# Two-sequence encoder layer: differential attention, memory attention, gated convolution, layer norm

A Trainium2 kernel in Tile, and a series of changes to it. Each change is traced through the code, then its result is given.

The kernel normalises two sequences, projects them, runs differential attention over four heads, attention over a memory and a gated convolution, then applies the output projection, the residual and a last layer norm. Each fp32 operand of the projections and of the attention products is split into a high and a low F32R part, and TensorE adds the products in PSUM. `run` issues one of twenty attention jobs (run 0 to run 19) while `fillers` supplies projection matmuls between its steps; the earlier jobs' `turn` and `av` calls follow in later runs, and the last ones in the closing loop, among the output-projection matmuls. A Python clock, `fl`, decides where in the code order the `after` and `extra` work is issued, and `tc.manual_schedule()` keeps that order on each engine's queue. Tiles share a fixed number of slots per tag, and a tile's first write waits until an earlier holder's readers are done.

## The inputs

The reference program's inputs, by name, type and shape:

~~~text
x_prompt: float32 [1, 1024, 1024]
x_sample: float32 [1, 1024, 1024]
mem_prompt: float32 [1, 256, 1024]
mem_sample: float32 [1, 256, 1024]
in_ln_g: float32 [1024]
in_ln_b: float32 [1024]
w_in: float32 [1, 1024, 3584]
w_mem_kv: float32 [1, 1024, 512]
lam_q1: float32 [1, 64]
lam_k1: float32 [1, 64]
lam_q2: float32 [1, 64]
lam_k2: float32 [1, 64]
subln_g: float32 [1, 128]
conv_w: float32 [1, 3, 256]
w_o: float32 [1, 1024, 1024]
ln_g: float32 [1, 1024]
ln_b: float32 [1, 1024]
~~~

## The kernel

This version passes the check below.

~~~python
import heapq
import math
from contextlib import ExitStack
import numpy as np
import concourse.bass as bass
import concourse.tile as tile
from concourse import mybir
from concourse.masks import make_identity
from concourse._compat import with_exitstack
F32 = mybir.dt.float32
F32R = mybir.dt.float32r
AF = mybir.ActivationFunctionType
ALU = mybir.AluOpType
AX = mybir.AxisListType
PSUM = bass.MemoryType.PSUM
DRAM = bass.MemoryType.DRAM
P = 128
D = 1024
S = 1024
HS = 512
KB = D // P
H = 4
DH = 64
NMEM = 256
ROT = 16
THETA = 500000.0
ALPHA = 2.0 ** 0.25
EPS = 1e-5
LAM_INIT = 0.8 - 0.6 * math.exp(0.0)
QSCALE = DH ** -0.5
Q0, K0, V0, G0 = 0, 512, 1024, 1536
CB, CC, CH, CG = 2048, 2304, 2560, 2816
QM, GM = 3072, 3328
MKV = 3584
X1, X2, X3 = 3000, 4200, 6200
PD = 1000
T0, T1 = 2500, 17000
N0, G1 = 14500, 2000
XL, Y1 = 24000, 3500
P2 = 2000
WS = 2500, 5000
W0, W1 = 2500, 1500
LAG = 2200
FD = 800
RD = 2500
MD = 800
XB = 2600
SETS = (("Q", 4), ("K", 4), ("V", 4), ("G", 4), ("CB", 2), ("CC", 2), ("CH", 2), ("CG", 2),
        ("QM", 2), ("GM", 2), ("MK", 2), ("MV", 2))
TILE = {}
for _n, _c in SETS:
    for _j in range(_c):
        TILE[_n, _j] = len(TILE)
NT = len(TILE)
SWAP = list(range(8, 16)) + list(range(8)) + list(range(16, 32))
MEMORDER = (0, 2, 1, 3)
def rope_tables():
    inv = (np.float32(THETA) ** (-np.arange(0, ROT, 2, dtype=np.float32) / np.float32(ROT))).astype(np.float32)
    ang = np.arange(S, dtype=np.float32)[:, None] * inv[None, :]
    cos, sin = np.cos(ang).astype(np.float32).T, np.sin(ang).astype(np.float32).T
    out = np.zeros((P, 2, S), np.float32)
    out[:, 0] = 1.0
    for r in (0, DH):
        out[r:r + 8, 0], out[r + 8:r + 16, 0] = cos, cos
        out[r:r + 8, 1], out[r + 8:r + 16, 1] = -sin, sin
    return out
class Flow:
    def __init__(self):
        self.t, self.n, self.due = 0.0, 0, []
    def pe(self, ns):
        self.t += ns
        while self.due and self.due[0][0] <= self.t:
            heapq.heappop(self.due)[2]()
    def after(self, ns, fn):
        done = []
        def once():
            if not done:
                done.append(True)
                fn()
        self.n += 1
        heapq.heappush(self.due, (self.t + ns, self.n, once))
        return once
    def flush(self):
        while self.due:
            self.t = max(self.t, self.due[0][0])
            heapq.heappop(self.due)[2]()
@with_exitstack
def encoder(ctx, tc, x0, x1, xt0, xt1, memt, wt, wo, cols, lam4, rope, ln_rows, y0, y1):
    nc = tc.nc
    X, XT, Y = (x0, x1), (xt0, xt1), (y0, y1)
    fl = Flow()
    after = fl.after
    ctx.enter_context(tc.manual_schedule())
    pool = ctx.enter_context(tc.tile_pool(name="sb", bufs=1))
    dram = ctx.enter_context(tc.tile_pool(name="dr", bufs=1, space=DRAM))
    psS = ctx.enter_context(tc.tile_pool(name="psS", bufs=2, space=PSUM))
    psF = ctx.enter_context(tc.tile_pool(name="psF", bufs=1, space=PSUM))
    psX = ctx.enter_context(tc.tile_pool(name="psX", bufs=1, space=PSUM))
    psO = ctx.enter_context(tc.tile_pool(name="psO", bufs=1, space=PSUM))
    BUFS = dict(wraw=2, wh=2, wl=2, kh=2, kl=2, qh=3, ql=3, vh=2, vl=2, e0=8, ev=5, gt=2, og=2, r0=4, small=16)
    def sb(shape, dt, tag, name):
        return pool.tile(shape, dt, tag=tag, name=name, bufs=BUFS.get(tag, 1))
    def bank(shape, name):
        return psX.tile(shape, F32, tag="x", name=name)
    dma = nc.sync.dma_start
    V, G, A, T = nc.vector, nc.gpsimd, nc.scalar, nc.tensor
    def hi_of(out, x, scale=1.0):
        G.tensor_scalar(out, x, scale, 1.0, op0=ALU.mult, op1=ALU.mult)
    def lo_of(out, x, hi, eng=None):
        (eng or V).tensor_tensor(out, x, hi.bitcast(F32), op=ALU.subtract)
    def flat(t, offset, ap):
        return bass.AP(tensor=t.tensor, offset=t.offset + offset, ap=ap)
    const = {}
    def constants():
        ident = const["ident"] = pool.tile([P, P], F32, name="ident")
        make_identity(nc, ident)
        ones = const["ones"] = pool.tile([P, 1], F32, name="ones")
        G.memset(ones, 1.0)
        mhalf = const["mhalf"] = pool.tile([P, 8], F32, name="mhalf")
        G.memset(mhalf, -0.5)
        ccol = const["ccol"] = pool.tile([P, 32], F32, name="ccol")
        dma(ccol, cols)
        lamt = const["lamt"] = sb([P, 4, DH], F32, "gt", "lamt")
        dma(lamt, flat(lam4, 0, [[0, P], [DH, 4], [1, DH]]))
        const["rope"] = pool.tile([P, 2, S], F32, name="ropet")
    def small_constants():
        ccol, lamt = const["ccol"], const["lamt"]
        gain = const["gain"] = pool.tile([P, 1], F32, name="gain")
        V.tensor_scalar(gain, ccol[:, 22:23], 0.5 * (1.0 - LAM_INIT), None, op0=ALU.mult)
        cwh = const["cwh"] = pool.tile([P, 2, 3], F32, name="cwh")
        V.tensor_scalar(cwh, ccol[:, 16:22].rearrange("p (j k) -> p j k", j=2), 0.5, None, op0=ALU.mult)
        lpr = sb([P, 2, DH], F32, "sq", "lpr")
        V.tensor_tensor(lpr[:, 0], lamt[:, 0], lamt[:, 1], op=ALU.mult)
        V.tensor_tensor(lpr[:, 1], lamt[:, 2], lamt[:, 3], op=ALU.mult)
        ls = pool.tile([P, 2], F32, name="ls")
        V.reduce_sum(ls, lpr, axis=AX.X)
        le = pool.tile([P, 2], F32, name="le")
        A.activation(le, ls, AF.Exp)
        lam = pool.tile([P, 1], F32, name="lam")
        V.tensor_scalar(lam, le[:, 0:1], le[:, 1:2], LAM_INIT, op0=ALU.subtract, op1=ALU.add)
        lamneg = const["lamneg"] = pool.tile([P, 1], F32, name="lamneg")
        V.tensor_scalar(lamneg, lam, -1.0, None, op0=ALU.mult)
    def dt_(shape, name):
        return dram.tile(shape, F32, name=name)
    g_d = [dt_([H, P, S], f"gate{g}") for g in range(2)]
    gm_d = [dt_([2, P, S], f"gm{g}") for g in range(2)]
    km_d = dt_([2, P, 2 * NMEM], "km")
    vm_d = dt_([4, P, NMEM], "vm")
    mix_d = [[dt_([KB, P, HS], f"mix{g}_{i}") for i in range(2)] for g in range(2)]
    st_d = [dt_([2, S], f"stat{g}") for g in range(2)]
    stats = [pool.tile([P, 2, 8], F32, name=f"st{g}") for g in range(2)]
    hT, W = {}, {}
    def new_hT(half):
        for k in range(KB):
            for n in "hl":
                hT[n, k, half] = sb([P, HS], F32R, f"{n}{k}_{half}", f"hT{n}{k}_{half}")
    def row_stats(g, t, xt):
        st = stats[g]
        bs = sb([P, 2, 6], F32, "small", "bs")
        for j in range(2):
            V.bn_stats(bs[:, j, :], xt[:, j * HS:(j + 1) * HS])
        mv = sb([P, 2], F32, "small", "mv")
        V.bn_aggr(mv, bs)
        nm = sb([P, 2], F32, "small", "nm")
        V.tensor_scalar(nm[:, 0:1], mv[:, 0:1], -1.0, None, op0=ALU.mult)
        V.tensor_scalar(nm[:, 1:2], mv[:, 1:2], EPS, None, op0=ALU.add)
        def finish():
            G.tensor_tensor(st[:, 1, t:t + 1], nm[:, 1:2], const["mhalf"][:, 0:1], op=ALU.pow)
            G.tensor_tensor(st[:, 0, t:t + 1], nm[:, 0:1], st[:, 1, t:t + 1], op=ALU.mult)
        after(PD, finish)
    xs = []
    def load_x(t):
        xs.append(sb([P, D], F32, ("kh", "kh", "kl", "kl", "vh", "vh", "vl", "vl")[t], "x"))
        dma(xs[t], X[0][t * P:(t + 1) * P, :])
    def norm_tile(t):
        st = stats[0]
        A.activation(xs[t], xs[t], AF.Identity, bias=st[:, 0, t:t + 1], scale=st[:, 1, t:t + 1])
    def norm_transpose(half, kb):
        gcol, bcol = const["ccol"][:, 0:8], const["ccol"][:, 8:16]
        pt = psS.tile([P, S], F32, tag="s", name="pt")[:, 0:HS]
        for i in range(4):
            T.transpose(pt[:, i * P:(i + 1) * P], xs[4 * half + i][:, kb * P:(kb + 1) * P], const["ident"])
        hf = sb([P, HS], F32, "ev", "hf")
        A.activation(hf, pt, AF.Identity, bias=bcol[:, kb:kb + 1], scale=gcol[:, kb:kb + 1])
        hi_of(hT["h", kb, half], hf)
        lo_of(hT["l", kb, half], hf, hT["h", kb, half])
        fl.pe(440)
    def keep_stats(g):
        def turn():
            pw = bank([16, P], "pst")
            T.transpose(pw, stats[g].rearrange("p i t -> p (i t)"), const["ident"])
            rw = sb([16, P], F32, "ev", "strw")
            A.activation(rw, pw, AF.Copy)
            fl.pe(110)
            after(800, lambda: dma(st_d[g].rearrange("i (t c) -> (i t) c", c=P), rw))
        extra.append((fl.t, turn))
    def stats_step(t):
        x = sb([P, D], F32, "cu" if t % 2 else "cy", "xs")
        dma(x, X[1][t * P:(t + 1) * P, :])
        def run():
            row_stats(1, t, x)
            if t == 7:
                after(3000, lambda: keep_stats(1))
        after(5000, run)
    def norm_rows(g, half, gap, tag, tag2, times, xs=None):
        gcol, bcol = const["ccol"][:, 0:8], const["ccol"][:, 8:16]
        rows = sb([P, 2, HS], F32, tag, "strow")
        dma(rows, flat(st_d[g], half * HS, [[0, P], [S, 2], [1, HS]]))
        shifts = sb([P, 2, HS], F32, tag2, "shifts")
        c = slice(half * HS, half * HS + HS)
        def step(kb):
            if xs:
                x = xs[kb // 2][:, kb % 2]
            else:
                x = sb([P, HS], F32, "ev", "xt")
                dma(x, XT[g][kb * P:(kb + 1) * P, c])
            hi, lo = hT["h", kb, half], hT["l", kb, half]
            gk, bk, shift = gcol[:, kb:kb + 1], bcol[:, kb:kb + 1], shifts[:, kb % 2]
            after(times[0], lambda: A.activation(shift, rows[:, 0], AF.Identity, bias=bk, scale=gk))
            after(times[0], lambda: V.scalar_tensor_tensor(x, x, gk, rows[:, 1], op0=ALU.mult, op1=ALU.mult))
            def close():
                if g:
                    G.tensor_tensor(x, x, shift, op=ALU.add)
                    hi_of(hi, x)
                else:
                    V.tensor_tensor(x, x, shift, op=ALU.add)
                    A.activation(hi, x, AF.Copy)
            after(times[1], close)
            after(times[2], lambda: lo_of(lo, x, hi))
        for kb in range(KB):
            after(kb * gap, lambda kb=kb: step(kb))
    raws, split = {}, {}
    def weights_load(key, c=slice(0, D)):
        if key not in raws:
            raws[key] = sb([P, D], F32, "wraw", "wraw")
        elif c.start == 0:
            return
        dma(raws[key][:, c], wt[TILE[key]][:, c])
    def weights_split(key, eng=None, parts=1):
        if key not in split:
            weights_load(key)
            raw = raws.pop(key)
            wh = sb([P, D], F32R, "wh", "wh")
            wl = sb([P, D], F32R, "wl", "wl")
            halves = [slice(i * HS, (i + 1) * HS) for i in range(2)]
            if parts > 1:
                for c in halves:
                    hi_of(wh[:, c], raw[:, c])
                    lo_of(wl[:, c], raw[:, c], wh[:, c], G)
            elif fillers.i < n_first:
                A.activation(wh, raw, AF.Copy) if fillers.i < 4 else hi_of(wh, raw)
                for c, e in zip(halves, (V, G)):
                    lo_of(wl[:, c], raw[:, c], wh[:, c], e)
            else:
                hi_of(wh, raw)
                if eng is V:
                    after(1500, lambda: lo_of(wl, raw, wh, V))
                else:
                    lo_of(wl, raw, wh, G)
            split[key] = wh, wl
    class Fillers:
        def __init__(self, items):
            self.items = items
            self.i = self.k = self.bank = 0
            self.tiles = [(it[0], it[1]) if it[0] not in ("do", "out") else None for it in items]
        def done(self):
            return self.i >= len(self.items)
        def ahead(self, i):
            out = []
            for key in self.tiles[i:]:
                if key is not None and (not out or out[-1] != key):
                    out.append(key)
                if len(out) == 3:
                    break
            return out
        def step(self):
            while not self.done() and self.items[self.i][0] == "do":
                self.items[self.i][1]()
                self.i += 1
            if self.done():
                return False
            name, j, g, half = self.items[self.i]
            if name == "out":
                outs[8 * g + j].passes(half, self.k)
                self.k += 1
                if self.k == KB:
                    self.i += 1
                    self.k = 0
                return True
            key = (name, j)
            if self.k == 0:
                keys = self.ahead(self.i)
                for old in [o for o in split if o not in keys[:2]]:
                    del split[old]
                weights_split(key)
                self.keys = keys
                self.ps = self.next_bank(f"p{name}")
            wh, wl = split[key]
            kb, ps = self.k, self.ps
            k = slice(kb * P, (kb + 1) * P)
            if name in ("MK", "MV"):
                hh, hl = memh[kb][:, 0], memh[kb][:, 1]
            else:
                hh, hl = hT["h", kb, half], hT["l", kb, half]
            T.matmul(ps, wh[:, k], hh, start=kb == 0, stop=False)
            T.matmul(ps, wh[:, k], hl, start=False, stop=False)
            T.matmul(ps, wl[:, k], hh, start=False, stop=kb == KB - 1)
            self.k += 1
            if self.k == 1:
                if len(self.keys) > 1:
                    weights_split(self.keys[1], None if self.tiles[self.i] == self.tiles[self.i - 1] or self.i < n_first else V)
                if len(self.keys) > 2:
                    weights_load(self.keys[2])
            if self.k == KB:
                self.i += 1
                self.k = 0
                EVAC[name](ps, j, g, half)
            fl.pe(650)
            return True
        def next_bank(self, name):
            self.bank ^= 1
            return psF.tile([P, HS], F32, tag=f"f{self.bank}", name=name)
        def left(self):
            return sum(KB for it in self.items[self.i:] if it[0] != "do") - self.k
    def store(dst, src, ns=1500):
        after(ns, lambda: dma(dst, src))
    QT, KT = {}, {}
    def rotated(ps, half, scale, outs):
        c, r = slice(half * HS, half * HS + HS), const["rope"]
        sw = sb([P, HS], F32, "ev", "sw")
        V.stream_shuffle(sw, ps, SWAP)
        t = sb([P, HS], F32, "ev", "rt")
        V.tensor_tensor(t, ps, r[:, 0, c], op=ALU.mult)
        hi, lo = outs
        def join():
            G.tensor_tensor(sw, sw, r[:, 1, c], op=ALU.mult)
            G.tensor_tensor(t, t, sw, op=ALU.add)
            after(RD, lambda: A.activation(hi, t, AF.Copy, scale=scale))
            after(RD + 1000, lambda: V.scalar_tensor_tensor(
                lo, t, scale, hi.bitcast(F32), op0=ALU.mult, op1=ALU.subtract))
        after(1500, join)
    def evac_q(ps, j, g, half):
        QT[g, j, half] = [sb([P, HS], F32R, tag, tag) for tag in ("qh", "ql")]
        rotated(ps, half, QSCALE, QT[g, j, half])
    def evac_k(ps, j, g, half):
        if (g, j) not in KT:
            KT[g, j] = [sb([P, S], F32R, tag, tag) for tag in ("kh", "kl")]
        rotated(ps, half, 1.0, [t[:, half * HS:half * HS + HS] for t in KT[g, j]])
    vhl = {}
    def evac_v(ps, j, g, half):
        s = sb([P, HS], F32, "ev", "vs")
        A.activation(s, ps, AF.Copy)
        if half == 0:
            vhl[g, j] = (sb([P, 8, P], F32R, "vh", "vh"), sb([P, 8, P], F32R, "vl", "vl"))
        vh, vl = (t[:, 4 * half:4 * half + 4, :] for t in vhl[g, j])
        def turn():
            pt = bank([P, 4, P], "pvt")
            for i in range(4):
                T.transpose(pt[:, i, :], s[:, i * P:(i + 1) * P], const["ident"])
            vt = sb([P, 4, P], F32, "ev", "vt")
            A.activation(vt, pt, AF.Copy)
            after(1500, lambda: hi_of(vh, vt))
            after(3000, lambda: lo_of(vl, vt, vh))
            fl.pe(440)
        extra.append((fl.t + 3000, turn))
    def silu2(out, ps):
        th = sb([P, HS], F32, "ev", "tanh")
        A.activation(th, ps, AF.Tanh, scale=0.5)
        V.scalar_tensor_tensor(out, th, 1.0, ps, op0=ALU.add, op1=ALU.mult)
    def evac_gate(dst):
        def go(ps, j, g, half):
            s = sb([P, HS], F32, "ev", "gs")
            silu2(s, ps)
            store(dst[g][j, :, half * HS:half * HS + HS], s, 2500)
        return go
    def evac_qm(ps, j, g, half):
        if j:
            hi, lo = [sb([P, HS], F32R, tag, tag) for tag in ("qh", "ql")]
        else:
            if half == 0:
                cv["qm"] = [sb([P, S], F32R, tag, tag) for tag in ("kh", "kl")]
            hi, lo = [t[:, half * HS:half * HS + HS] for t in cv["qm"]]
        QT[g, "m", j, half] = hi, lo
        t = sb([P, HS], F32, "ev", "qms")
        A.activation(t, ps, AF.Copy, scale=QSCALE)
        after(1500, lambda: hi_of(hi, t))
        after(3000, lambda: lo_of(lo, t, hi))
    cv = {}
    def evac_cc(ps, j, g, half):
        s = sb([P, HS], F32, "ev", "ccs")
        A.activation(s, ps, AF.Copy)
        cv["c", half] = s
    def evac_ch(ps, j, g, half):
        if half == 0:
            cv["u"] = sb([P, S + 2], F32, "cu", "u")
            G.memset(cv["u"][:, 0:1], 0.0)
            G.memset(cv["u"][:, S + 1:S + 2], 0.0)
        u = cv["u"]
        V.tensor_tensor(u[:, 1 + half * HS:1 + half * HS + HS], ps, cv["c", half], op=ALU.mult)
        if half == 1:
            y = cv["y"] = sb([P, S], F32, "cy", "yc")
            cwh = const["cwh"]
            G.tensor_scalar(y, u[:, 0:S], cwh[:, j, 0:1], 1.0, op0=ALU.mult, op1=ALU.mult)
            for k in (1, 2):
                for i in range(2):
                    c = slice(i * HS, i * HS + HS)
                    after(1500 * (2 * k + i), lambda c=c, k=k: V.scalar_tensor_tensor(
                        y[:, c], u[:, k + c.start:k + c.stop], cwh[:, j, k:k + 1], y[:, c], op0=ALU.mult, op1=ALU.add))
    def evac_cb(ps, j, g, half):
        y = cv["y"][:, half * HS:half * HS + HS]
        V.tensor_tensor(y, ps, y, op=ALU.mult)
    def evac_cg(ps, j, g, half):
        s2 = sb([P, HS], F32, "ev", "s2")
        silu2(s2, ps)
        y = cv["y"]
        def join():
            G.tensor_tensor(s2, s2, y[:, half * HS:half * HS + HS], op=ALU.mult)
            store(mix_d[g][half][4 + j], s2, 2000)
        after(2000, join)
    memh = []
    def load_mem(kb):
        raw = sb([P, HS], F32, ("th", "tl", "og", "cu")[kb % 4], "mraw")
        dma(raw, memt[kb])
        memh.append([sb([P, 2, HS], F32R, "e0", "memh"), raw])
    def split_mem(kb):
        t, raw = memh[kb]
        A.activation(t[:, 0], raw, AF.Copy)
        lo_of(t[:, 1], raw, t[:, 0])
        memh[kb] = t
    def evac_mk(ps, j, g, half):
        s = sb([P, HS], F32, "ev", "mks")
        A.activation(s, ps, AF.Copy)
        store(km_d[j], s)
    def evac_mv(ps, j, g, half):
        s = sb([P, HS], F32, "ev", "mvs")
        A.activation(s, ps, AF.Copy)
        def turn():
            pt = bank([P, 4, P], "pmt")
            for i in range(4):
                T.transpose(pt[:, i, :], s[:, i * P:(i + 1) * P], const["ident"])
            o = sb([P, 4, P], F32, "ev", "mvo")
            A.activation(o, pt, AF.Copy)
            fl.pe(440)
            store(vm_d.rearrange("t p c -> p t c")[:, :, j * P:(j + 1) * P], o)
        extra.append((fl.t + 2000, turn))
    EVAC = dict(Q=evac_q, K=evac_k, V=evac_v, G=evac_gate(g_d), CB=evac_cb, CC=evac_cc, CH=evac_ch,
                CG=evac_cg, QM=evac_qm, GM=evac_gate(gm_d), MK=evac_mk, MV=evac_mv)
    extra, busy = [], [0.0]
    def run_extra():
        while extra:
            due = min(extra, key=lambda x: x[0])
            if due[0] > fl.t or busy[0] > fl.t:
                return
            extra.remove(due)
            due[1]()
            busy[0] = fl.t + XB
    class Job:
        def __init__(self, g, h, half):
            self.g, self.h, self.half = g, h, half
            self.mem = h is None
            self.tiles, self.late = [], []
        def load_memory(self):
            g = self.g
            self.kraw = sb([P, 2, NMEM], F32, "ev", "kmraw")
            dma(self.kraw, km_d.rearrange("j p c -> p j c")[:, :, g * NMEM:(g + 1) * NMEM])
            self.vraw = sb([P, 2, NMEM], F32, "ev", "vmraw")
            dma(self.vraw, vm_d[2 * g:2 * g + 2].rearrange("t p c -> p t c"))
        def split_memory(self):
            kh, kl = sb([P, 2, NMEM], F32R, "kmh", "kmh"), sb([P, 2, NMEM], F32R, "kml", "kml")
            A.activation(kh, self.kraw, AF.Copy)
            v = sb([P, 8, 2, DH], F32R, "vm", "vmst")
            raw = self.vraw.rearrange("p t (h d) -> p (t h) d", d=DH)
            hi_of(v[:, :, 0, :], raw)
            def low():
                lo_of(kl, self.kraw, kh)
                lo_of(v[:, :, 1, :], raw, v[:, :, 0, :])
            after(LAG, low)
            self.k = kh, kl
            self.v = v
        def load_gates(self):
            self.gt = []
            for p in range(2 if self.mem else 1):
                gt = sb([P, HS], F32, "gt", "gt")
                src = gm_d[self.g][p] if self.mem else g_d[self.g][self.h]
                dma(gt, src[:, self.half * HS:self.half * HS + HS])
                self.gt.append(gt)
        def score(self, qt):
            if self.mem:
                return self.score_mem(qt)
            g, h = self.g, self.h
            ps = [psS.tile([P, S], F32, tag="s", name="ps") for c in range(2)]
            (qh, ql), (kh, kl) = QT[g, h, self.half], KT[g, h]
            for j in range(2):
                n = slice(j * HS, j * HS + HS)
                for i, (q, k) in enumerate(((qh, kh), (qh, kl), (ql, kh))):
                    for c in range(2):
                        r = slice(c * DH, c * DH + DH)
                        T.matmul(ps[c][:, n], q[r, qt * P:(qt + 1) * P], k[r, n], start=i == 0, stop=i == 2)
            if qt == 0:
                self.r0 = sb([P, 4], F32, "r0", "r0")
            sm = sb([P, 2], F32, "small", "sm")
            mx = sb([P, 2], F32, "small", "mx")
            e = [sb([P, S], F32, f"e{c}", f"e{c}") for c in range(2)]
            for c in range(2):
                V.tensor_reduce(mx[:, c:c + 1], ps[c], AX.X, ALU.max, negate=True)
                A.activation(e[c], ps[c], AF.Exp, bias=mx[:, c:c + 1], accum_out=sm[:, c:c + 1])
            r = sb([P, 2], F32, "small", "r")
            def combine():
                st = sb([P, 1], F32, "small", "ssum")
                V.reciprocal(r, sm)
                V.tensor_scalar(st, sm[:, 0:1], r[:, 1:2], const["lamneg"], op0=ALU.mult, op1=ALU.mult)
                V.tensor_copy(self.r0[:, qt:qt + 1], r[:, 0:1])
                V.scalar_tensor_tensor(e[0], e[1], st, e[0], op0=ALU.mult, op1=ALU.add)
            self.late.append(after(4500, combine))
            self.tiles.append(e[0])
            fl.pe(1400)
        def score_mem(self, qt):
            ps = psS.tile([P, S], F32, tag="s", name="ps")
            kh, kl = self.k
            for j in range(2):
                qh, ql = QT[self.g, "m", j, self.half]
                for i, (q, k) in enumerate(((qh, kh), (qh, kl), (ql, kh))):
                    for c in range(2):
                        r = slice(c * DH, c * DH + DH)
                        n = c * HS + j * NMEM
                        T.matmul(ps[:, n:n + NMEM], q[r, qt * P:(qt + 1) * P], k[r, j, :], start=i == 0, stop=i == 2)
            mx = sb([P, 4], F32, "small", "mxm")
            V.tensor_reduce(mx, ps.rearrange("p (h m) -> p h m", h=4), AX.X, ALU.max, negate=True)
            e = sb([P, S], F32, "e0", "em")
            sm = sb([P, 4], F32, "small", "smm")
            for h in range(H):
                s = slice(h * NMEM, (h + 1) * NMEM)
                A.activation(e[:, s], ps[:, s], AF.Exp, bias=mx[:, h:h + 1], accum_out=sm[:, h:h + 1])
            r = sb([P, 4], F32, "small", "rm")
            def norm(h):
                if h == 0:
                    V.reciprocal(r, sm)
                s = slice(h * NMEM, (h + 1) * NMEM)
                G.tensor_scalar(e[:, s], e[:, s], r[:, h:h + 1], 1.0, op0=ALU.mult, op1=ALU.mult)
            for h in range(H):
                self.late.append(after(3000 + MD * h, lambda h=h: norm(h)))
            self.tiles.append(e)
            fl.pe(800)
        def turn(self, s):
            while self.late:
                self.late.pop(0)()
            b = 2 * (MEMORDER[s] if self.mem else s)
            pt = psS.tile([P, S], F32, tag="s", name="pt")
            for u in range(2):
                for i in range(4):
                    T.transpose(pt[:, u * HS + i * P:u * HS + (i + 1) * P],
                                self.tiles[i][:, (b + u) * P:(b + u + 1) * P], const["ident"])
            th = sb([P, S], F32R, "th", "th")
            tl = sb([P, S], F32R, "tl", "tl")
            def halves():
                A.activation(th, pt, AF.Copy)
                self.t = th, tl, after(1800, lambda: lo_of(tl, pt, th))
            self.t = th, tl, after(400, halves)
            fl.pe(880)
        def av(self, s):
            while len(self.t) > 2:
                fn = self.t[2]
                self.t = self.t[:2]
                fn()
            th, tl = self.t
            if s == 0 or self.mem:
                self.po = psO.tile([P, HS], F32, tag="o", name="po")
            for u in range(2):
                c = slice(u * HS, u * HS + HS)
                if self.mem:
                    v = self.v[:, u * 4 + s].rearrange("p s d -> p (s d)")
                    T.matmul(self.po, v, th[:, c], start=u == 0, stop=False)
                    T.matmul(self.po, v, tl[:, c], start=False, stop=u == 1)
                else:
                    k, end = 2 * s + u, s == 3 and u == 1
                    vh, vl = vhl[self.g, self.h]
                    T.matmul(self.po, vh[:, k, :], th[:, c], start=k == 0, stop=False)
                    T.matmul(self.po, vl[:, k, :], th[:, c], start=False, stop=False)
                    T.matmul(self.po, vh[:, k, :], tl[:, c], start=False, stop=end)
            fl.pe(920 if self.mem else 1380)
            if self.mem:
                self.end_mem(s)
            elif s == 3:
                self.end_head()
        def end_mem(self, h):
            po, p, r0 = self.po, h // 2, (h % 2) * DH
            if h % 2 == 0:
                self.og = sb([P, HS], F32, "og", "ogm")
            og = self.og
            A.activation(og[r0:r0 + DH, :], po[DH:P, :], AF.Copy)
            V.tensor_tensor(og[r0:r0 + DH, :], po[0:DH, :], og[r0:r0 + DH, :], op=ALU.add)
            if h % 2 == 1:
                gt = self.gt[p]
                V.scalar_tensor_tensor(og, og, 0.5, gt, op0=ALU.mult, op1=ALU.mult)
                store(mix_d[self.g][self.half][6 + p], og)
        def end_head(self):
            po = self.po
            self.sq = sb([P, HS], F32, "sq", "sq")
            A.activation(self.sq, po, AF.Square)
            self.og = sb([P, HS], F32, "og", "og")
            V.scalar_tensor_tensor(self.og, po, const["gain"], self.gt[0], op0=ALU.mult, op1=ALU.mult)
            extra.append((fl.t + 5000, self.rms))
        def rms(self):
            pr = bank([P, 4], "pr")
            for i in range(4):
                T.matmul(pr[:, i:i + 1], self.sq[:, i * P:(i + 1) * P], const["ones"], start=True, stop=True)
            ms, r0 = sb([P, 4], F32, "small", "ms"), self.r0
            V.scalar_tensor_tensor(ms, pr, 1.0 / P, r0, op0=ALU.mult, op1=ALU.mult)
            rs = sb([P, 4], F32, "small", "rs")
            G.tensor_tensor(ms, ms, r0, op=ALU.mult)
            G.tensor_scalar(ms, ms, 1.0, EPS, op0=ALU.mult, op1=ALU.add)
            G.tensor_tensor(ms, ms, const["mhalf"][:, 0:4], op=ALU.pow)
            G.tensor_tensor(rs, ms, r0, op=ALU.mult)
            g, h, half, og = self.g, self.h, self.half, self.og
            rd = dram.tile([4, P], F32, name=f"rd{g}_{h}_{half}")
            def rows():
                pw = bank([4, P], "pw")
                T.transpose(pw, rs, const["ident"])
                rw = sb([4, P], F32, "sq", "rw")
                V.tensor_copy(rw, pw)
                fl.pe(110)
                after(2500, lambda: dma(rd, rw))
                after(12000, lambda: spread())
                def spread():
                    self.rb = sb([P, HS], F32, "sq", "rb")
                    dma(self.rb, flat(rd, 0, [[0, P], [1, HS]]))
                def fin():
                    G.tensor_tensor(og, og, self.rb, op=ALU.mult)
                    store(mix_d[g][half][h], og)
                after(17000, fin)
            extra.append((fl.t + 6000, rows))
            fl.pe(100)
    def job_steps(job, prev, prev2, nxt):
        out = []
        memory = nxt and nxt.mem and not job.mem
        for s in range(4):
            out.append([lambda s=s: job.score(s)])
            if s == 0 and prev2:
                out[-1].append(lambda: prev2.av(3))
            if s and prev:
                out[-1].append(lambda s=s: prev.av(s - 1))
            if prev and s == (0 if prev.mem else 1):
                out[-1].append(prev.load_gates)
            out.append([lambda s=s: prev.turn(s)] if prev else [])
            out += [[], []]
            if s == 1 and memory:
                out[-1].append(nxt.load_memory)
            out.append([])
            if s == 2 and memory:
                out[-1].append(nxt.split_memory)
            if s == 3 and nxt and nxt.mem and job.mem:
                out[-1].append(lambda: (setattr(nxt, "k", job.k), setattr(nxt, "v", job.v)))
        return out
    def run(steps, until):
        total = fillers.left() - sum(KB for it in fillers.items[until:] if it[0] != "do")
        done = 0
        for n, step in enumerate(steps):
            for fn in step:
                fn()
            while done < total * (n + 1) // len(steps):
                fillers.step()
                done += 1
                run_extra()
    def load_wo(n, gap):
        def step(kb):
            raw = sb([P, HS], F32, "ev", "woraw")
            dma(raw, wo[kb * P:(kb + 1) * P, n * HS:(n + 1) * HS])
            wh = sb([P, HS], F32R, f"h{kb}_{n}", f"woh{kb}_{n}")
            wl = sb([P, HS], F32R, f"l{kb}_{n}", f"wol{kb}_{n}")
            W[kb, n] = wh, wl
            def split():
                hi_of(wh, raw)
                after(1200, lambda: lo_of(wl, raw, wh))
            after(WS[n], split)
        for kb in range(KB):
            after(kb * gap, lambda kb=kb: step(kb))
    W["rows"] = []
    def load_rows():
        i = len(W["rows"])
        for tag in ("wh", "wl"):
            r = sb([P, D], F32, tag, f"lnrow{i}")
            dma(r, flat(ln_rows, len(W["rows"]) * D, [[0, P], [1, D]]))
            W["rows"].append(r)
    class Out:
        def __init__(self, g, t):
            self.g, self.t = g, t
        def load(self):
            g, t = self.g, self.t
            self.mr = sb([P, KB, P], F32, "wraw", "mraw")
            dma(self.mr, mix_d[g][t // 4].rearrange("k p c -> p k c")[:, :, (t % 4) * P:(t % 4 + 1) * P])
            self.xt = sb([P, D], F32, ("kh", "kl", "cu", "cy", "e1", "kh", "e0", "e0")[t] if g == 0 else "e0", "xr")
            dma(self.xt, X[g][t * P:(t + 1) * P, :])
        def prepare(self):
            tags = ("e1", "kl") if (self.g, self.t) == (0, 1) else ("vh", "vl")
            self.mh = sb([P, KB, P], F32R, tags[0], "mixh")
            A.activation(self.mh, self.mr, AF.Copy)
            self.ml = sb([P, KB, P], F32R, tags[1], "mixl")
            self.late = after(1500, lambda: lo_of(self.ml, self.mr, self.mh))
        def residual(self):
            xt, st = self.xt, stats[self.g]
            ag, ab = W["rows"][0:2]
            A.activation(xt, xt, AF.Identity, bias=st[:, 0, self.t:self.t + 1], scale=st[:, 1, self.t:self.t + 1])
            after(1000, lambda: V.tensor_tensor(xt, xt, ag, op=ALU.mult))
            for n in range(2):
                c = slice(n * HS, n * HS + HS)
                after(2200 + 2000 * n, lambda c=c: G.tensor_tensor(xt[:, c], xt[:, c], ab[:, c], op=ALU.add))
        def passes(self, n, kb):
            if kb == 0:
                self.ps = fillers.next_bank("pout")
                self.late()
            wh, wl = W[kb, n]
            for ti, (a, b) in enumerate(((self.mh, wh), (self.mh, wl), (self.ml, wh))):
                T.matmul(self.ps, a[:, kb, :], b, start=kb == 0 and ti == 0, stop=kb == KB - 1 and ti == 2)
            if kb == KB - 1:
                c = slice(n * HS, n * HS + HS)
                V.tensor_tensor(self.xt[:, c], self.ps, self.xt[:, c], op=ALU.add)
                if n == 0:
                    self.bs = sb([P, 2, 6], F32, "small", "bso")
                V.bn_stats(self.bs[:, n, :], self.xt[:, c])
                if n == 1:
                    self.finish()
            fl.pe(650)
        def finish(self):
            lg, lb = W["rows"][2:4]
            mv = sb([P, 2], F32, "small", "mvo")
            V.bn_aggr(mv, self.bs)
            ve = sb([P, 1], F32, "small", "veo")
            G.tensor_scalar(ve, mv[:, 1:2], 1.0, EPS, op0=ALU.mult, op1=ALU.add)
            G.tensor_tensor(ve, ve, const["mhalf"][:, 0:1], op=ALU.pow)
            y = self.xt
            def centre(c):
                V.scalar_tensor_tensor(y[:, c], y[:, c], mv[:, 0:1], lg[:, c], op0=ALU.subtract, op1=ALU.mult)
            def scale(c):
                V.scalar_tensor_tensor(y[:, c], y[:, c], ve, lb[:, c], op0=ALU.mult, op1=ALU.add)
                dst = Y[self.g][self.t * P:(self.t + 1) * P, c]
                if self.g == 0 and self.t < 4:
                    store(dst, y[:, c], 3000)
                else:
                    A.dma_start(dst, y[:, c])
            for n in range(2):
                c = slice(n * HS, n * HS + HS)
                after(FD * n, lambda c=c: centre(c))
                after(FD * (2 + n), lambda c=c: scale(c))
    def items(g, names, halves):
        return [(n.rstrip("0123456789"), int(n.lstrip("BCGHKMQV") or 0), g, half)
                for n in names.split() for half in halves]
    both, last, tail = (0, 1), "G3 QM0 QM1 GM0 GM1", "GM0 GM1 CB1 CG1"
    plan = [
        [(0, "V0 G0", (1,)), (0, "K1", both)], [(0, "Q1 V1 CC0", both)], [(0, "G1 CH0 CB0", both)],
        [(0, "CG0 Q2 K2 V2", both)], [(0, "G2 CC1 CH1", both)], [(0, "CB1 Q3 K3 V3", both)],
        [(0, "CG1", both), (0, last, (0,))], [(0, last, (1,))],
        [(1, "Q0 K0 V0 G0 G1", (0,))], [(1, "G1 G0 V0 K0 Q0", (1,))],
        [(1, "K1 V1", both)], [(1, "Q1 CC0", both)], [(1, "CH0 CB0", both)], [(1, "Q2 K2 V2", both)],
        [(1, "G2 CG0", both)], [(1, "Q3 K3 V3", both)], [(1, "G3 QM0", both), (1, "QM1", (0,))],
        [(1, "QM1", (1,)), (1, "CC1 CH1", both)], [(1, tail, (0,))], [(1, tail, (1,))],
    ]
    its = [("MK", 0, 0, 0), ("MK", 1, 0, 0), ("MV", 0, 0, 0), ("MV", 1, 0, 0)]
    its += items(0, "V0 G0 Q0 K0", (0,)) + items(0, "K0 Q0", (1,))
    n_first = len(its)
    until = []
    for group in plan:
        for g, names, halves in group:
            its += items(g, names, halves)
        until.append(len(its))
    outs = [Out(g, t) for g in range(2) for t in range(8)]
    def start_out():
        outs[0].load()
        outs[1].load()
        after(4000, outs[0].prepare)
    def rows_out():
        load_rows()
        after(3000, lambda: [G.tensor_scalar(r, r, ALPHA, 1.0, op0=ALU.mult, op1=ALU.mult) for r in W["rows"][:2]])
        after(4000, outs[0].residual)
    def ahead(t, what, ns=0):
        def go():
            for w in what.split():
                after(ns, getattr(outs[t], w)) if ns else getattr(outs[t], w)()
        return ("do", go)
    n_last = len(its) - 1
    its[n_last:] = [("do", rows_out), its[n_last], ("do", load_rows), ("do", outs[1].prepare), ("do", lambda: load_wo(1, W1))]
    its[n_last - 1:n_last - 1] = [("do", lambda: after(1500, start_out))]
    until[-1] = len(its)
    its += [ahead(2, "load"), ("out", 0, 0, 0), ahead(1, "residual"), ahead(2, "prepare", P2), ("out", 1, 0, 0), ahead(2, "residual"),
            ahead(3, "load"), ("out", 2, 0, 0), ("out", 0, 0, 1), ahead(3, "prepare residual"), ahead(4, "load"),
            ("out", 1, 0, 1), ("out", 2, 0, 1)]
    for t in range(3, 16):
        its += [("out", t % 8, t // 8, 0)]
        if t < 15:
            its += [ahead(t + 1, "prepare residual")]
        if t < 14:
            its += [ahead(t + 2, "load")]
        its += [("out", t % 8, t // 8, 1)]
    fillers = Fillers(its)
    early = []
    jobs = [Job(g, h, half) for g in range(2) for h in (0, 1, 2, 3, None) for half in range(2)]
    a, b = slice(0, HS), slice(HS, D)
    weights_load(("MK", 0), a)
    load_mem(0)
    weights_load(("MK", 0), b)
    for kb in range(1, KB):
        load_mem(kb)
    weights_load(("MK", 1), a)
    weights_load(("MK", 1), b)
    constants()
    load_x(0)
    load_x(1)
    weights_split(("MK", 0), parts=2)
    weights_load(("MV", 0))
    load_x(2)
    load_x(3)
    for kb in range(KB):
        split_mem(kb)
    weights_split(("MK", 1), parts=2)
    new_hT(0)
    new_hT(1)
    small_constants()
    for t in range(8):
        if t > 3:
            after(2500 + 1500 * (t - 4), lambda t=t: load_x(t))
        at = T0 + 1600 * t if t < 4 else T1 + 1600 * (t - 4)
        after(at, lambda t=t: row_stats(0, t, xs[t]))
        if t < 4:
            after(at + 1700, lambda t=t: norm_tile(t))
    after(T1 + 4 * 1600 + 1500, lambda: keep_stats(0))
    after(T1, lambda: dma(const["rope"], rope))
    xq = []
    def load_xt():
        for k in range(4):
            xq.append(sb([P, 2, HS], F32, "e0", "xq"))
            dma(xq[k], xt0[2 * k * P:2 * (k + 1) * P, HS:S].rearrange("(k p) c -> p k c", p=P))
    after(XL, load_xt)
    after(T1 + 4 * 1600 + 4000, lambda: norm_rows(0, 1, G1, "e1", "cu", (Y1, Y1 + 1000, Y1 + 2500), xq))
    for kb in range(KB):
        early.append((N0 + 900 * kb, lambda kb=kb: norm_transpose(0, kb)))
    while fillers.i < n_first:
        fillers.step()
        run_extra()
        while early and early[0][0] <= fl.t:
            early.pop(0)[1]()
    prev = prev2 = None
    for n, job in enumerate(jobs):
        if n == 19:
            load_wo(0, W0)
        if n < 2:
            for i in range(4):
                after(1000 + 8000 * i, lambda t=4 * n + i: stats_step(t))
        if n in (7, 8):
            new_hT(n - 7)
            norm_rows(1, n - 7, 3300, *(("cu", "cy") if n == 8 else ("cy", "cu")), (X1, X2, X3))
        run(job_steps(job, prev, prev2, jobs[n + 1] if n + 1 < len(jobs) else None), until[n])
        prev, prev2 = job, prev
    for s in range(4):
        prev.av(s - 1) if s else prev2.av(3)
        if s == 0:
            prev.load_gates()
        for k in range(2):
            fillers.step()
            run_extra()
        prev.turn(s)
        for k in range(7):
            fillers.step()
            run_extra()
    prev.av(3)
    while not fillers.done():
        fillers.step()
    fl.flush()
def kernel(x_prompt, x_sample, mem_prompt, mem_sample, in_ln_g, in_ln_b, w_in, w_mem_kv,
           lam_q1, lam_k1, lam_q2, lam_k2, subln_g, conv_w, w_o, ln_g, ln_b):
    import concourse.bacc as bacc
    from concourse.bass_utils import run_bass_kernel_spmd
    def a(v):
        return np.asarray(v)
    w = np.concatenate([a(w_in)[0], a(w_mem_kv)[0]], axis=1)
    wt = w.reshape(KB, P, NT, P).transpose(2, 1, 0, 3).reshape(NT, P, KB * P)
    memt = np.concatenate([a(mem_prompt)[0].T, a(mem_sample)[0].T], axis=1).reshape(KB, P, 2 * NMEM)
    cols = np.zeros((P, 32), np.float32)
    cols[:, 0:8] = a(in_ln_g).reshape(KB, P).T
    cols[:, 8:16] = a(in_ln_b).reshape(KB, P).T
    cols[:, 16:22] = a(conv_w)[0].reshape(3, 2, P).transpose(2, 1, 0).reshape(P, 6)
    cols[:, 22] = a(subln_g)[0]
    lam4 = np.concatenate([a(lam_q1), a(lam_k1), a(lam_q2), a(lam_k2)], axis=0)
    ln_rows = np.stack([a(in_ln_g), a(in_ln_b), a(ln_g).reshape(-1), a(ln_b).reshape(-1)])
    arrays = {
        "x0": a(x_prompt)[0], "x1": a(x_sample)[0], "xt0": a(x_prompt)[0].T, "xt1": a(x_sample)[0].T, "memt": memt, "wt": wt,
        "wo": a(w_o)[0], "cols": cols, "lam4": lam4, "rope": rope_tables(), "ln_rows": ln_rows,
    }
    arrays = {f"in_{n}": np.ascontiguousarray(v) for n, v in arrays.items()}
    nc = bacc.Bacc("TRN2", target_bir_lowering=False, num_devices=1, dynamic_dma_scratch_size=1024)
    args = [nc.dram_tensor(n, v.shape, mybir.dt.from_np(v.dtype), kind="ExternalInput").ap() for n, v in arrays.items()]
    args += [nc.dram_tensor(f"out_{i}", (S, D), F32, kind="ExternalOutput").ap() for i in range(2)]
    with tile.TileContext(nc) as tc:
        encoder(tc, *args)
    r = run_bass_kernel_spmd(nc, [arrays], core_ids=[0])
    return tuple(r.results[0][f"out_{i}"].reshape(1, S, D) for i in range(2))
~~~

## The check

Each version is built for the chip and then run in the instruction-level simulator with its race detector on. The run must end, and the outputs must be finite and agree with the reference within bounds. A version can fail by a data race (a PSUM bank conflict among them), a semaphore race, a deadlock, NaN or inf, wrong values, a read of memory that it has not written, or a refusal by the build. The simulator fills memory that was never written with NaN and refuses most reads of bytes that still belong to an earlier tile. Tile gives a tile its slot at its first write; tiles of one tag take their slots in the order in which the code first writes them, while other ready work may be reordered; a deadlock over slots is found when the kernel is built.

## Change 1, to the kernel above

~~~diff
--- before.py
+++ after.py
@@ -584,11 +584,12 @@
                 self.end_head()
         def end_mem(self, h):
             po, p, r0 = self.po, h // 2, (h % 2) * DH
+            bot = sb([DH, HS], F32, "ev", "bot")
+            A.activation(bot, po[DH:P, :], AF.Copy)
             if h % 2 == 0:
                 self.og = sb([P, HS], F32, "og", "ogm")
             og = self.og
-            A.activation(og[r0:r0 + DH, :], po[DH:P, :], AF.Copy)
-            V.tensor_tensor(og[r0:r0 + DH, :], po[0:DH, :], og[r0:r0 + DH, :], op=ALU.add)
+            V.tensor_tensor(og[r0:r0 + DH, :], po[0:DH, :], bot, op=ALU.add)
             if h % 2 == 1:
                 gt = self.gt[p]
                 V.scalar_tensor_tensor(og, og, 0.5, gt, op0=ALU.mult, op1=ALU.mult)
~~~

The change has `end_mem` copy `po[DH:P, :]` into a new "ev" tile `bot`, which the VectorE add reads in place of the `og` rows. Two things are to be checked: whether the add pairs the right rows when `bot` starts at partition 0 and `og` at `r0`, and whether the "ev" slots can serve `bot` without a cyclic wait.

`po[0:DH, :]` and `bot` both start at partition 0 and span 64 rows, while the output starts at `r0`, 0 or 64. Row i of the sum is `po[i] + po[64 + i]`, written to `og[r0 + i]`. So the pairing is right.

`load_wo(1, W1)` runs in the first `fillers.step()` of the closing loop and issues a `woraw` load every 1500. Each is last read by a VectorE `lo_of` issued at least 5000 + 1200 later. Two filler steps, `turn(0)`, seven filler steps and `av(0)` put `fl.t` at 7650, where the `lo_of` of `kb` 0 and the load of `kb` 5 are issued. When `end_mem(0)` then writes `bot`, `kb` 1 to 5 fill the five "ev" slots.

ScalarE waits for `kb` 1 to be released. Its `lo_of` is due at 8850, so it stands on VectorE behind the add of this `end_mem`. That add reads `bot`, which ScalarE cannot write. Slot, `lo_of`, add and `bot` wait on one another.

Verdict: it deadlocks.

Result: the version deadlocked.

~~~text
DeadlockException: Deadlock detected!
Tile bot_9219 (needed by I-9220, InstActivation from kernel.py::588) is waiting for a slot of tag 'ev' of pool 'sb' (bufs=5); all of that tag's slots are held by woraw_9161, woraw_9173, woraw_9184, woraw_9198, woraw_9215.
If the tiles on a line above must be live at the same time, raise bufs= for their tag or give some of them another tag.
  line 892, in kernel: with tile.TileContext(nc) as tc:
~~~

## Change 2, to the kernel above

~~~diff
--- before.py
+++ after.py
@@ -44,7 +44,6 @@
 FD = 800
 RD = 2500
 MD = 800
-XB = 2600
 SETS = (("Q", 4), ("K", 4), ("V", 4), ("G", 4), ("CB", 2), ("CC", 2), ("CH", 2), ("CG", 2),
         ("QM", 2), ("GM", 2), ("MK", 2), ("MV", 2))
 TILE = {}
@@ -189,7 +188,7 @@
         def turn():
             pw = bank([16, P], "pst")
             T.transpose(pw, stats[g].rearrange("p i t -> p (i t)"), const["ident"])
-            rw = sb([16, P], F32, "ev", "strw")
+            rw = sb([16, P], F32, "sq", "strw")
             A.activation(rw, pw, AF.Copy)
             fl.pe(110)
             after(800, lambda: dma(st_d[g].rearrange("i (t c) -> (i t) c", c=P), rw))
@@ -453,7 +452,6 @@
                 return
             extra.remove(due)
             due[1]()
-            busy[0] = fl.t + XB
     class Job:
         def __init__(self, g, h, half):
             self.g, self.h, self.half = g, h, half
@@ -554,7 +552,7 @@
             tl = sb([P, S], F32R, "tl", "tl")
             def halves():
                 A.activation(th, pt, AF.Copy)
-                self.t = th, tl, after(1800, lambda: lo_of(tl, pt, th))
+                self.t = th, tl, after(1200, lambda: lo_of(tl, pt, th))
             self.t = th, tl, after(400, halves)
             fl.pe(880)
         def av(self, s):
@@ -584,11 +582,12 @@
                 self.end_head()
         def end_mem(self, h):
             po, p, r0 = self.po, h // 2, (h % 2) * DH
+            bot = sb([DH, HS], F32, "sq", "bot")
+            A.activation(bot, po[DH:P, :], AF.Copy)
             if h % 2 == 0:
                 self.og = sb([P, HS], F32, "og", "ogm")
             og = self.og
-            A.activation(og[r0:r0 + DH, :], po[DH:P, :], AF.Copy)
-            V.tensor_tensor(og[r0:r0 + DH, :], po[0:DH, :], og[r0:r0 + DH, :], op=ALU.add)
+            V.tensor_tensor(og[r0:r0 + DH, :], po[0:DH, :], bot, op=ALU.add)
             if h % 2 == 1:
                 gt = self.gt[p]
                 V.scalar_tensor_tensor(og, og, 0.5, gt, op0=ALU.mult, op1=ALU.mult)
@@ -619,33 +618,32 @@
                 rw = sb([4, P], F32, "sq", "rw")
                 V.tensor_copy(rw, pw)
                 fl.pe(110)
-                after(2500, lambda: dma(rd, rw))
-                after(12000, lambda: spread())
+                after(1500, lambda: dma(rd, rw))
+                after(5000, lambda: spread())
                 def spread():
                     self.rb = sb([P, HS], F32, "sq", "rb")
                     dma(self.rb, flat(rd, 0, [[0, P], [1, HS]]))
                 def fin():
                     G.tensor_tensor(og, og, self.rb, op=ALU.mult)
                     store(mix_d[g][half][h], og)
-                after(17000, fin)
+                after(9500, fin)
             extra.append((fl.t + 6000, rows))
             fl.pe(100)
-    def job_steps(job, prev, prev2, nxt):
+    def job_steps(job, prev, nxt):
         out = []
         memory = nxt and nxt.mem and not job.mem
         for s in range(4):
             out.append([lambda s=s: job.score(s)])
-            if s == 0 and prev2:
-                out[-1].append(lambda: prev2.av(3))
-            if s and prev:
-                out[-1].append(lambda s=s: prev.av(s - 1))
+            out.append([])
+            if prev:
+                out.append([lambda s=s: prev.turn(s)])
+                out.append([])
+                out.append([lambda s=s: prev.av(s)])
             if prev and s == (0 if prev.mem else 1):
                 out[-1].append(prev.load_gates)
-            out.append([lambda s=s: prev.turn(s)] if prev else [])
-            out += [[], []]
-            if s == 1 and memory:
-                out[-1].append(nxt.load_memory)
-            out.append([])
+            if s == 1:
+                if memory:
+                    out[-1].append(nxt.load_memory)
             if s == 2 and memory:
                 out[-1].append(nxt.split_memory)
             if s == 3 and nxt and nxt.mem and job.mem:
@@ -837,7 +835,7 @@
         run_extra()
         while early and early[0][0] <= fl.t:
             early.pop(0)[1]()
-    prev = prev2 = None
+    prev = None
     for n, job in enumerate(jobs):
         if n == 19:
             load_wo(0, W0)
@@ -847,20 +845,19 @@
         if n in (7, 8):
             new_hT(n - 7)
             norm_rows(1, n - 7, 3300, *(("cu", "cy") if n == 8 else ("cy", "cu")), (X1, X2, X3))
-        run(job_steps(job, prev, prev2, jobs[n + 1] if n + 1 < len(jobs) else None), until[n])
-        prev, prev2 = job, prev
+        run(job_steps(job, prev, jobs[n + 1] if n + 1 < len(jobs) else None), until[n])
+        prev = job
     for s in range(4):
-        prev.av(s - 1) if s else prev2.av(3)
         if s == 0:
             prev.load_gates()
-        for k in range(2):
+        prev.turn(s)
+        for k in range(6):
             fillers.step()
             run_extra()
-        prev.turn(s)
-        for k in range(7):
+        prev.av(s)
+        for k in range(3):
             fillers.step()
             run_extra()
-    prev.av(3)
     while not fillers.done():
         fillers.step()
     fl.flush()
~~~

The change runs each `av(s)` after its own `turn(s)`, drops the `XB` spacing, shortens several delays, and puts `strw` and `bot` in tag "sq". Two things are to be checked: whether each holder of the single "sq" slot can finish before the next one's first write, and whether every job's four `turn`/`av` pairs run once, in order, with `th` and `tl` written.

`sq` is written in `end_head` at a time T and last read by the matmuls of `rms`, due at T + 5000. `rows` writes `rw` 6000 later and stores it after 1500; `rb` is loaded at 5000 and read by `fin` at 9500. That ends near T + 22000, and `end_head` calls lie at least 33040 apart. `keep_stats(1)` is due 33000 into run 1, whose `av(3)` comes at 43890 or later, so `strw` precedes the first `sq`. Each `bot` is read by the add issued next. One, from `av(1)` in run 9, is issued just after the load of `rb` and before `fin`. ScalarE waits there, but `fin` needs only `og` and `rb`, and GpSimd receives nothing in between, so the slot is freed.

`job_steps` appends `turn(s)`, an empty entry and `av(s)` for each `s`; the closing loop does the same for the last job. `av` calls `self.t[2]` until two members remain, so `th` and `tl` are written before their matmuls, and `once` prevents a repeat. `av(s)` precedes `turn(s + 1)`, so one slot each suffices.

Verdict: it passes the check.

Result: the version passed the check.

## Change 3, to the kernel above

~~~diff
--- before.py
+++ after.py
@@ -231,6 +231,8 @@
             after(kb * gap, lambda kb=kb: step(kb))
     raws, split = {}, {}
     def weights_load(key, c=slice(0, D)):
+        if key in split:
+            return
         if key not in raws:
             raws[key] = sb([P, D], F32, "wraw", "wraw")
         elif c.start == 0:
@@ -244,9 +246,12 @@
             wl = sb([P, D], F32R, "wl", "wl")
             halves = [slice(i * HS, (i + 1) * HS) for i in range(2)]
             if parts > 1:
-                for c in halves:
-                    hi_of(wh[:, c], raw[:, c])
-                    lo_of(wl[:, c], raw[:, c], wh[:, c], G)
+                for i, c in enumerate(halves):
+                    if key[1] and i == 0:
+                        A.activation(wh[:, c], raw[:, c], AF.Copy)
+                    else:
+                        hi_of(wh[:, c], raw[:, c])
+                    lo_of(wl[:, c], raw[:, c], wh[:, c], V if key[1] and i == 0 else G)
             elif fillers.i < n_first:
                 A.activation(wh, raw, AF.Copy) if fillers.i < 4 else hi_of(wh, raw)
                 for c, e in zip(halves, (V, G)):
~~~

The change makes `weights_load` return for a key already in `split`, and moves the first-half split of `("MK", 1)` to ScalarE and VectorE. Two things are to be checked: whether every key skipped this way still has live `wh` and `wl` or is loaded again before use, and whether the moved instructions can complete in their new queues before the matmuls that read them.

`weights_load(self.keys[2])` meets a key in `split` only where the item order is X, Y, X: `Q0 K0 K0 Q0` among the first items and `G0 G1 G1 G0` for `g` 1. At the first Q0 the keys are Q0, K0, Q0, and the load is skipped. At K0 they are K0, Q0, V0, and the `del` spares `keys[:2]`. Q0 and K0 then fill the two `wh` and two `wl` slots; V0's split takes K0's slots, and Q0 keeps its pair until the second Q0 has read it. G0 is kept likewise by the keys G1, G0, V0. For `g` 1, Q0 is in neither `split` nor `raws` when GM0 looks two keys ahead, so it is loaded anew.

The moved ScalarE copy follows eight `split_mem` copies, and the moved `lo_of` follows eight on VectorE. `mraw` tiles 4, 5 and 7 reuse the `th`, `tl` and `cu` slots that `split_mem` 0, 1 and 3 release earlier in those queues. The `("MK", 1)` loads come after them into the second, free `wraw` slot. Columns 0 to 511 and 512 to 1023 have separate writers, both ahead of the matmuls.

Verdict: it passes the check.

Result: the version passed the check.

## Change 4, to the kernel above

~~~diff
--- before.py
+++ after.py
@@ -620,21 +620,24 @@
                 V.tensor_copy(rw, pw)
                 fl.pe(110)
                 after(2500, lambda: dma(rd, rw))
-                after(12000, lambda: spread())
+                after(9000, lambda: spread())
                 def spread():
                     self.rb = sb([P, HS], F32, "sq", "rb")
                     dma(self.rb, flat(rd, 0, [[0, P], [1, HS]]))
                 def fin():
                     G.tensor_tensor(og, og, self.rb, op=ALU.mult)
                     store(mix_d[g][half][h], og)
-                after(17000, fin)
+                after(13500, fin)
             extra.append((fl.t + 6000, rows))
             fl.pe(100)
     def job_steps(job, prev, prev2, nxt):
         out = []
         memory = nxt and nxt.mem and not job.mem
         for s in range(4):
-            out.append([lambda s=s: job.score(s)])
+            if not job.mem:
+                out.append([lambda s=s: job.score(s)])
+            else:
+                out.append([lambda i=i: job.score(i) for i in (s, s + 1)] if s % 2 == 0 else [])
             if s == 0 and prev2:
                 out[-1].append(lambda: prev2.av(3))
             if s and prev:
~~~

The change issues memory-job scores in pairs at steps 0 and 2, and moves `spread` to 9000 and `fin` to 13500. Two things are to be checked: whether the `psS`, "e0" and "small" slots can serve two `score_mem` calls in a row without a cyclic wait, and whether `rw`, `rb` and the next "sq" tile still follow one another in order.

`score_mem` takes one of the two `psS` slots, and its readers, one `tensor_reduce` and four exponentials, are issued in the same call. The `pt` of the preceding `turn` has readers due 400 and then 1800 later, and at least seven filler steps (4550) pass before a pair starts. No reader of a held slot stands behind the pair. "e0" holds four tiles of `prev` until its `turn(3)` and four of the job, eight in eight slots; the job before was read in the previous run. A pair takes six "small" tiles, last read 800 + 3000 + 2400 = 6200 after its start, and the second pair is at least 10400 later, so the sixteen slots are not exhausted.

`rw` is written in `rows`, about 12000 after `end_head`, and its store is issued 2500 later. `spread` follows at 9000 and `fin` at 13500, so `rb` is last read near 26000. The next "sq" tile is the next job's `sq`, at least 33040 after the first. `sq`, `rw`, `rb` and the next `sq` each find the reader of the one before already issued.

Verdict: it passes the check.

Result: the version passed the check.
